# A change to a kernel

A Trainium2 kernel in raw Bass. Each change is traced through the code before it is run; then its result is given, and at the end why.

## The inputs

From the reference program:

~~~python
D_MODEL = 1024
BATCH = 1
SEQ = 512
DEPTH = 1
D_MIX = D_MODEL
A_WIDTH = D_MIX // 4
A_GROUPS = 4
A_GROUP_DIM = A_WIDTH // A_GROUPS
A_CHUNK = 128
B_WIDTH = D_MIX // 4
B_EXPAND = 64
B_HEADS = B_WIDTH // B_EXPAND
B_KDIM = B_EXPAND
B_VDIM = B_WIDTH // B_HEADS
B_FDIM = B_HEADS * B_KDIM
B_CHUNK = 128
C_WIDTH = D_MIX - A_WIDTH - B_WIDTH
C_HEAD_DIM = 64
C_HEADS = C_WIDTH // C_HEAD_DIM
C_BLOCK = 128
COL_WIDTHS = (A_WIDTH, A_WIDTH, A_WIDTH,
              B_FDIM, B_FDIM, B_WIDTH, B_WIDTH,
              C_WIDTH, C_WIDTH, C_WIDTH, C_WIDTH, C_HEADS)
D_IN = 3 * A_WIDTH + 2 * B_FDIM + 2 * B_WIDTH + 4 * C_WIDTH + C_HEADS
NORM_EPS = 1e-6
F_FLOOR = 1e-30
DEPTH_2 = 2
GRID_W = 64
BLOCK_Q = 128
EPS = 1e-6
N_BRANCH = 4
A_HEADS = 4
A_DH = 128
A_WIDTH_2 = A_HEADS * A_DH
A_CONV = 3
B_HEADS_2 = 8
B_KV = 2
B_DH = 64
B_WIDTH_2 = B_HEADS_2 * B_DH
ROPE_THETA = 10000.0
C_HEADS_2 = 8
C_DH = 64
C_WIDTH_2 = C_HEADS_2 * C_DH
C_WIN_R = 8
C_WIN_C = 16
D_HEADS = 4
def setup_inputs(seed=0):
    out = dict(first_inputs(seed))
    for name, value in second_inputs(seed + 1).items():
        if name != "x":
            out[name + "_2"] = value
    return out
def setup_inputs(seed=0):
    import zlib
    import numpy as np
    out = dict(_drawn_inputs(seed))
    spreads = {}
    factors = {'gmlp_ln_g': 8.0,
     'gmlp_ln_b': 8.0,
     'gmlp_b_s': 2.868,
     'hgrn_onorm_g': 3.458,
     'a_norm_g_2': 6.76,
     'b_qnorm_g_2': 8.0,
     'b_knorm_g_2': 8.0,
     'c_rpb_2': 51.767,
     'd_lambda_k1_2': 3.116,
     'd_subln_g_2': 4.403,
     'norm2_g_2': 2.961,
     'final_g_2': 8.186}
    for name, (base, spread) in spreads.items():
        noise = np.random.default_rng([zlib.crc32(name.encode()), seed]).standard_normal(out[name].shape)
        drawn = base * np.exp(spread * noise) if base else spread * noise
        out[name] = jnp.asarray(drawn.astype(out[name].dtype))
    for name, factor in factors.items():
        out[name] = (out[name] * factor).astype(out[name].dtype)
    return out
~~~

## The kernel

This version passes the check below. Parts that the changes do not touch are left out, as marked.

~~~python
from contextlib import ExitStack
import numpy as np
import concourse.bass as bass
from concourse import mybir
F32 = mybir.dt.float32
F32R = mybir.dt.float32r
BF16 = mybir.dt.bfloat16
U32 = mybir.dt.uint32
ACT = mybir.ActivationFunctionType
ALU = mybir.AluOpType
AX = mybir.AxisListType.X
P = 128
SEQ = 512
NT = SEQ // P
D = 1024
KD = D // P
DEPTH = 2
EPS = 1e-6
BIG = 1e30
# ... lines 20 to 22 left out
DH = 64
SCALE = DH ** -0.5
# ... lines 25 to 34 left out
GRID_R, GRID_C = 8, 64
WIN_C = 32
NAT_KEYS = GRID_R * WIN_C
# ... lines 38 to 45 left out
GATE_ROWS = 36
SPLIT_ROWS = 64 + GATE_ROWS
GATE_BANK = 5
class Block:
    def __init__(self, name, weight, row0, kchunks, col0, cols, orient, src="h", gates=False, order=None, by_tile=False, bank0=0,
                 beside=None):
        self.name, self.weight, self.row0, self.kchunks = name, weight, row0, kchunks
        self.col0, self.cols, self.orient, self.src, self.gates = col0, cols, orient, src, gates
        if gates:
            self.banks, self.bank0, self.units = 1, GATE_BANK, [(0, kchunks)]
        else:
            self.banks, self.bank0 = NT if orient == "tok" else cols // P, bank0
            self.units = [(k, 2) for k in order or range(0, kchunks, 2)]
        self.by_tile = by_tile
        self.parts = [(col0, cols)]
        if beside:
            self.parts.append(beside)
            self.cols += beside[1]
def block1_dense():
    w, o = "w_in", "w_out"
    return {
        "FL": Block("FL", w, 0, KD, 3840, 8, "feat", gates=True),
        "BF": Block("BF", w, 0, KD, 768, 512, "feat"),
        "BI": Block("BI", w, 0, KD, 1280, 512, "tok"),
        "UV": Block("UV", w, 0, KD, 0, 512, "tok"),
        "AZ": Block("AZ", w, 0, KD, 512, 256, "tok"),
# ... lines 72 to 79 stand in the diff
FFN_COL0 = [sum(FFN_COLS[:f]) for f in range(len(FFN_COLS))]
COL2 = dict(AQ=0, AK=512, AV=1024, AO=1536, AG=2048, BQ=2064, BKV=2576, CQ=2832, CK=3344,
            CV=3856, DQ=4368, DK=4880, DV=5392, GL=5904)
def block2_dense(l):
    w = f"w_in_2:{l}"
    out = {n: Block(n, w, 0, KD, COL2[n], 512, "feat" if n in ("AQ", "AK", "CQ", "CK", "DQ", "DK") else "tok")
           for n in ("AQ", "AK", "AV", "AO", "BQ", "CQ", "CK", "CV", "DQ", "DK", "DV")}
    out["BKV"] = Block("BKV", w, 0, KD, COL2["BKV"], 256, "tok", beside=(COL2["AG"], 16))
    for b in range(4):
        for half in range(2):
            out[f"G{b}{half}"] = Block(f"G{b}{half}", w, 0, KD, COL2["GL"] + 1024 * b + 512 * half, 512, "feat")
            out[f"U{b}{half}"] = Block(f"U{b}{half}", f"w_up_{'abcd'[b]}_2:{l}", 0, 4, 512 * half, 512, "feat", "y")
    for half in range(2):
        out[f"O{half}"] = Block(f"O{half}", f"w_out_2:{l}", 0, KD, 512 * half, 512, "tok", by_tile=half == 1)
# ... lines 94 to 97 left out
        for half in range(2):
            out[f"FD{f}{half}"] = Block(f"FD{f}{half}", f"w_ffn_down_2:{l}", FFN_COL0[f], n // P, 512 * half,
                                        512, "tok", "y", by_tile=half == 1 and f == len(FFN_COLS) - 1)
    return out
ORDER1 = ["BF", "FL", "BI", "CQ", "CK", "CV", "CZ", "UV", "AZ", "O0", "O1"]
def ffn_order():
    order = ["FG0", "FU0"]
# ... lines 105 to 137 left out
class Count:
    def __init__(self):
        self.seen = {}
    def __call__(self, name, more=1):
        self.seen[name] = self.seen.get(name, 0) + more
        return self.seen[name]
    def at(self, name):
        return self.seen.get(name, 0)
# ... lines 146 to 158 left out
def diff_items():
    return [dict(kind="diff", h=h, t=t, comp=c, kmax=SEQ, head=h, q=((4 * c + h) // 2, h % 2),
# ... lines 161 to 164 left out
def keeps_k(items, g):
    rows = row_groups(items)
    return g >= 2 and rows[g][1] == rows[g - 2][1]
# ... lines 168 to 174 stand in the diff
def y_numbers(items, n):
    y0 = n.at("ys")
    n("ys", sum(weighs(it) for it in items))
# ... lines 178 to 207 left out
def build(nc, a, out):
# ... lines 209 to 214 left out
    with ctx:
# ... lines 216 to 218 left out
        merged = sb("merged", [P, NT, D])
        hH = sb("hH", [P, KD, SEQ], F32R)
        hL = sb("hL", [P, KD, SEQ], F32R)
# ... lines 222 to 229 left out
        ytok = sb("ytok", [P, NT, SEQ])
# ... lines 231 to 242 left out
        at = [0]
# ... lines 244 to 280 left out
        def view(t, off, shape):
            n = int(np.prod(shape))
            v = t[:, off:off + n]
            if len(shape) == 1:
                return v
            names = "abcd"[:len(shape)]
            kw = {names[i]: shape[i] for i in range(len(shape))}
            return v.rearrange("p (" + " ".join(names) + ") -> p " + " ".join(names), **kw)
# ... lines 289 to 291 left out
        tflat = tab[:, :]
# ... lines 293 to 296 left out
        ptflat = sbufPT[:, :, :].rearrange("p t d -> p (t d)")
# ... lines 298 to 314 left out
        bank = [ctx.enter_context(nc.psum_tensor(f"bank{i}", [P, SEQ], F32)) for i in range(8)]
        SC, TP, PV = 4, 6, 7
        scaled = [gflat[:, 1024 * i:1024 * i + 1024] for i in range(2)]
        decay = set1[:, 4096:5120]
        ke, qe = view(gflat, 0, (2, SEQ)), view(gflat, 2048, (2, SEQ))
        keT = view(gflat, 1024, (3, 2, P))
        states = view(gflat, 3072, (3, 2, DH))
        row_i, row_f, row_w, row_m = (yflat[0:GATE_ROWS, 512 * i:512 * i + 512] for i in range(4))
        q_split, k_twice, k_low = ([t[:, j, :] for t in (yH, yL)] for j in range(3))
        row_b = gflat[0:GATE_ROWS, 2560:3072]
        cq_t, sq_t, ck_t, sk_t = (view(tflat, 256 * i, (NT, DH)) for i in range(4))
# ... lines 326 to 332 stand in the diff
        squared = view(set1, 4096, (4 * NT, P))
        names = """
            x_tile0 x_tile1 x_tile2 x_tile3 ident_norm consts masks_ready landed0 landed1 landed2 w_hi w_lo groups free0 free1 free2 free3 free4 free5
            act_step dve_step gp_step
            one_set half_ready norm_sq norm_ms norm_sd rstd_ready gained_ready xn_ready xn2_ready tp_done tp_hi tp_free
            left_ready right_ready
            sc_done hi_done split_done k_low_done mx_done ex_done pt_done ptev pv_done y_done
            tab_dma0 tab_dma1 bias_dma0 bias_dma1 table_ready mask_dma v_out v_moved e_done qk_done p_done o_done hh_done
            sq_ready ms_ready sd_ready conv_done conv_tanh merged_ready merged_hi merged_lo qk_ready row_abs row_log rows_ready pad_zero logits_done rowt_done rowt_read mcol_ready
            tanh_ready ropeq_ready y_ready hid_hi hid_ready
# ... lines 343 to 349 stand in the diff
        free = [S[f"free{j}"] for j in range(GATE_BANK + 1)]
        block = ctx.enter_context(nc.Block())
        def wsrc(b, k0, kn):
            name, _, l = b.weight.partition(":")
# ... lines 354 to 357 left out
        def raw_view(u):
            b, k0, kn, _ = units[u]
            return wraw[:, u % RAW_SLOTS, 0:kn * b.cols].rearrange("p (k n) -> p k n", k=kn)
        landed_at, parts_seen = [], [0] * RAW_SLOTS
        for u, (b, _, _, _) in enumerate(units):
            parts_seen[u % RAW_SLOTS] += len(b.parts)
            landed_at.append(16 * parts_seen[u % RAW_SLOTS])
        def w_views(u):
            b, k0, kn, _ = units[u]
# ... lines 367 to 393 left out
        def _(sp):
# ... lines 395 to 397 left out
            def weight(u):
                b, k0, kn, _ = units[u]
# ... lines 400 to 420 left out
        def _(pool):
            def zeros(after):
# ... lines 423 to 425 left out
                pool.memset(k_low[1][0:DH, :].bitcast(F32), 0.0).then_inc(S["low_zero"], 1)
# ... lines 427 to 436 left out
            pool.wait_ge(S["lvl_done"], 4 * LEVELS)
            pool.dma_start(view(gflat, 0, (4, P)), a["w_sT"]).then_inc(S["gp_step"], 16)
            for i, name in enumerate(("gmlp_ln_g", "gmlp_ln_b")):
# ... lines 440 to 451 stand in the diff
                for d in range(2):
                    pool.dma_start(scan_max[4 * d:4 * d + 4, :], row_f[32 * d:32 * d + 4, :]).then_inc(S["scan_out"], 16)
                pool.wait_ge(S["scan_out"], 32 * (l + 1))
                pool.wait_ge(S["groups"], by_name[(l + 1, "AQ")].groups_end)
                for d in range(2):
                    src = bass.AP(tensor=scan_max.tensor, offset=4 * d * SEQ, ap=[[0, P], [SEQ, 4], [1, SEQ]])
                    pool.dma_start(highest[d], src).then_inc(S["scan_rows"], 16)
                for s in range(32):
                    i, (h, j, back, _, _) = 32 * l + s, scan_step(s)
                    diag = sbufS[:, i % 3, j * P:(j + 1) * P]
                    pool.wait_ge(S["e_done"], i + 1)
                    pool.affine_select(diag, diag, [[-1 if back else 1, P]], ALU.is_ge, no_weight, base=0,
                                       channel_multiplier=1 if back else -1).then_inc(S["m_done"], 1)
# ... lines 465 to 478 left out
                pool.wait_ge(S["pv_done"], 32 + 80 * l + 32)
# ... lines 480 to 492 left out
            pool.wait_ge(S["groups"], by_name[(DEPTH, "O0")].groups_end)
            pool.dma_start(final_g, bcast_rows(a["final_g_2"], D)).then_inc(S["gp_step"], 16)
        @block.tensor
        def _(pe):
            n = Count()
            unit = [0]
            def group(b, i, t, chunk=None, hidden=None):
                u = b.first_unit + i
                _, k0, kn, _ = units[u]
# ... lines 502 to 507 left out
                for kk in range(kn):
# ... lines 509 to 511 left out
                    for j in (0, 1, 2) if chunk is None else (0, 2, 1):
                        if chunk is not None and j < 2:
                            pe.wait_ge(S["tp_free" if j else "tp_hi"], chunk[j] + kk + 1)
# ... lines 515 to 518 left out
                        if b.orient == "tok":
                            mm = pe.matmul(bank[t][:, 0:b.cols], act_part[:, k, t * P:(t + 1) * P], w_part[:, kk, :],
                                           start=first, stop=last)
                        else:
                            mm = pe.matmul(bank[b.bank0 + t][:, :], w_part[:, kk, t * P:(t + 1) * P], act_part[:, k, :],
                                           start=first, stop=last)
                mm.then_inc(S["groups"], 1)
            def dense(l, name, fresh=0, between=None, start=0, stop=None, each=None, hidden=None,
# ... lines 527 to 531 left out
                for i, (_, kn) in list(enumerate(b.units))[start:stop]:
                    chunk += kn
                    if fresh and not (by_chunk and i == 0):
                        pe.wait_ge(S["tp_free"], chunk)
                    if gated is not None:
                        pe.wait_ge(S["merged_lo"], gated + chunk - n.at("tp"))
# ... lines 538 to 546 left out
            def transposes(src, chunks, ready, count, each=0, halves=True, banks=None):
                if count:
                    pe.wait_ge(S[ready], n(ready, count))
                for k in chunks if isinstance(chunks, tuple) else range(chunks):
                    if each:
                        pe.wait_ge(S[ready], n(ready, each))
                    i = n("tp") - 1
                    n("tp_hi", int(halves))
                    if i >= TR_BANKS:
                        pe.wait_ge(S["tp_free"], i - TR_BANKS + 1)
                    dst = bank[banks[k] if banks else SC + i % TR_BANKS]
                    for t in range(NT):
                        mm = pe.transpose(dst[:, t * P:(t + 1) * P], src[:, t, k * P:(k + 1) * P],
                                          ident[:, :])
                    mm.then_inc(S["tp_done"], 1)
            def normed(l, name, last=None, late_right=False):
                b = by_name[(l, name)]
                c0, h0 = n.at("tp"), n.at("tp_hi")
                left, right = n.at("xn_ready"), n.at("xn2_ready")
                for sem, count in (("tp", KD), ("tp_hi", KD), ("xn_ready", NT), ("xn2_ready", NT)):
# ... lines 567 to 598 left out
                for t in range(b.banks):
                    if t:
                        pe.wait_ge(S["tp_free"], c0 + t + 2)
# ... lines 602 to 605 left out
                    if t == 1:
                        for tt in range(NT):
                            mm = turn(7, tt)
                        mm.then_inc(S["tp_done"], 1)
                dense(l, name, KD, start=1)
            def softmax(items, v, side):
# ... lines 612 to 615 left out
                pe.wait_ge(S["tp_free"], n.at("tp"))
                pe.wait_ge(S["low_zero"], n("low_zero"))
                for s in range(max(len(items) + 3, len(side))):
                    if s < len(items):
# ... lines 620 to 624 left out
                        kmax, dst = it["kmax"], bank[SC + i % 2]
                        tok = slice(it["t"] * P, (it["t"] + 1) * P)
# ... lines 627 to 633 left out
                        mm = pe.matmul(dst[:, 0:kmax], q_split[slot][:, tok], k_low[slot][:, keys], start=False,
                                       stop=kind != "fox")
                        if kind == "fox":
                            pe.matmul(dst[:, 0:kmax], row_sel[0:SPLIT_ROWS, it["h"]:it["h"] + 1].to_broadcast(
                                [SPLIT_ROWS, P]), row_nm[0:SPLIT_ROWS, 0:kmax], start=False, stop=True)
                            mm = pe.matmul(dst[:, kmax - P:kmax], ident16[:, :], causal16[:, :], start=False, stop=True,
                                           skip_group_check=True)
                        mm.then_inc(S["sc_done"], 1)
# ... lines 642 to 645 left out
                    if 2 <= s < len(items) + 2 and weighs(items[s - 2]):
# ... lines 647 to 649 left out
                        elif by_feature(kind):
                            pe.wait_ge(S["p_scaled"], n("p_scaled"))
# ... lines 652 to 655 left out
                        for c in range(it["kmax"] // P):
                            mm = pe.transpose(bank[TP][:, c * P:(c + 1) * P], sbufS[:, y % 3, c * P:(c + 1) * P],
                                              ident[:, :])
                        mm.then_inc(S["pt_done"], 1)
                    if 3 <= s < len(items) + 3 and weighs(items[s - 3]) and not by_feature(kind):
                        it, y = items[s - 3], nth_y[s - 3]
                        pe.wait_ge(S["ptev"], y + 1)
                        if y >= 1:
                            pe.wait_ge(S["y_done"], y)
                        nk = it["kmax"] // P
                        c0, w = it["v"]
                        for c in range(nk):
                            mm = pe.matmul(bank[PV][:, 0:w], sbufPT[:, y % 2, c * P:(c + 1) * P],
                                           v[:, c, c0:c0 + w],
                                           start=c == 0, stop=c == nk - 1)
                        mm.then_inc(S["pv_done"], 1)
            def head_values(it, y, v):
# ... lines 673 to 680 stand in the diff
                                       weights[:, :, c * P:(c + 1) * P], start=c < 2, stop=c >= 2)
                else:
                    for t in range(NT):
                        for c in range(2):
                            half = slice(DH * c, DH * c + DH)
                            mm = pe.matmul(bank[PV][half, t * P:(t + 1) * P], nat_values(t, c)[:, c0:c0 + w],
                                           weights[:, t, c * P:(c + 1) * P], start=True, stop=True)
                mm.then_inc(S["pv_done"], NT)
# ... lines 689 to 695 left out
            def mlstm(l, side):
                i0 = 32 * l
                for s in range(36):
# ... lines 699 to 710 left out
                    if s in SCAN_VALUES:
# ... lines 712 to 721 left out
                        for sj in srcs:
                            mm = pe.matmul(dst[:, 0:P + 1], pmat[:, back, sj, t * P:(t + 1) * P],
                                           v1a[:, sj, h, :], start=sj == srcs[0], stop=sj == srcs[-1])
                        mm.then_inc(S["o_done"], 1)
            def hgrn_keys():
                pe.wait_ge(S["ke_ready"], 1)
                for m in range(3):
                    for g in range(2):
                        mm = pe.transpose(bank[TP + m // 2][:, (2 * (m % 2) + g) * P:(2 * (m % 2) + g + 1) * P],
                                          ke[:, g, m * P:(m + 1) * P], ident[:, :])
                    mm.then_inc(S["keT_done"], 1)
            def hgrn_updates():
                pe.wait_ge(S["keT_read"], 2)
                for m in range(3):
                    for g in range(2):
                        mm = pe.matmul(bank[SC + m // 2][:, (2 * (m % 2) + g) * P:(2 * (m % 2) + g + 1) * P],
                                       keT[:, m, g, :], vi[:, m, g * P:(g + 1) * P], start=True, stop=True)
                    mm.then_inc(S["upd_done"], 1)
            def hgrn_level(lev):
                def level():
# ... lines 742 to 747 left out
                    for pair in (0, 2):
                        if lev:
                            pe.wait_ge(S["lvl_used"], 4 * (lev - 1) + pair + 2)
                        for m in range(NT):
                            tok = slice(m * P, (m + 1) * P)
                            for h in (pair, pair + 1):
                                r = slice(DH * (h % 2), DH * (h % 2) + DH)
                                mm = pe.matmul(bank[SC + h][:, tok], kl[r, h // 2, tok], ql[r, h // 2, tok],
                                               start=True, stop=True)
                                if m == NT - 1:
                                    mm.then_inc(S["lvl_done"], 1)
# ... lines 759 to 765 left out
            def hgrn_across():
                for pair in (0, 2):
                    for m in range(1, NT):
                        for h in (pair, pair + 1):
                            r = slice(DH * (h % 2), DH * (h % 2) + DH)
                            mm = pe.matmul(bank[SC + h][:, m * DH:(m + 1) * DH], qe[r, h // 2, m * P:(m + 1) * P],
                                           states[r, m - 1, h // 2, :], start=False, stop=m == NT - 1,
                                           skip_group_check=True)
                            if m == NT - 1:
                                mm.then_inc(S["ho_done"], 1)
            def gmlp():
                pe.wait_ge(S["vn_ready"], 1)
                pe.wait_ge(S["tp_free"], n.at("tp"))
                for g in range(4):
                    mm = pe.matmul(bank[TP + g // 2][:, (g % 2) * 256:(g % 2) * 256 + 256],
                                   gflat[:, g * P:(g + 1) * P], vv[:, :, g * DH:(g + 1) * DH], start=True, stop=True)
                    mm.then_inc(S["mix_done"], 1)
# ... lines 783 to 788 left out
            dense(0, "CZ", each={(i, 1): hgrn_level(4 + i) for i in range(4)})
            dense(0, "UV", stop=1, each={(0, 0): hgrn_within, (0, 1): hgrn_across})
            for name in ("CQ", "CK", "CV"):
                evacuated(by_name[(0, name)])
# ... lines 793 to 801 stand in the diff
            dense(0, "O0", 6, gated_part, each={(2, 1): lambda: transposes(merged, (0, 1), "y_ready", 1)})
            dense(0, "O1")
            for l in range(DEPTH):
                L = l + 1
# ... lines 806 to 809 left out
                def logit_rows(i):
                    if i == 0:
                        evacuated(B("BKV")[0])
                        for t in range(NT):
                            mm = pe.transpose(bank[GATE_BANK][0:SPLIT_ROWS, t * P:(t + 1) * P],
                                              gate_tok[:, t, 0:SPLIT_ROWS], ident[:, :])
                        mm.then_inc(S["logits_done"], 1)
                dense(L, "BQ", between=logit_rows)
                def row_columns(i):
                    if i == 0:
                        pe.wait_ge(S["rows_ready"], l + 1)
                        for t in range(NT):
                            for w, row in enumerate((row_w, row_m)):
                                mm = pe.transpose(bank[TP][:, (2 * t + w) * GATE_ROWS:(2 * t + w + 1) * GATE_ROWS],
                                                  row[:, t * P:(t + 1) * P], ident[0:GATE_ROWS, 0:GATE_ROWS])
                        mm.then_inc(S["rowt_done"], 1)
# ... lines 826 to 833 left out
                pe.wait_ge(S["tp_free"], n.at("tp"))
# ... lines 835 to 878 left out
        def _(act):
# ... lines 880 to 884 left out
            def split(u):
                if u >= len(units):
                    return
                b, k0, kn, _ = units[u]
# ... lines 889 to 949 left out
            def hi_chunks(chunks, dst, scale, banks=None):
                for k in chunks if isinstance(chunks, tuple) else range(chunks):
                    i = n("tp") - 1
                    act.wait_ge(S["tp_done"], n("tp_done"))
                    src = bank[banks[k] if banks else SC + i % TR_BANKS]
                    A(dst[:, k, :], src[:, :], ACT.Copy, scale=scale(k)).then_inc(S["tp_hi"], 1)
            def turned_hi(columns=False):
                act.wait_ge(S["y_done"], n.at("ys"))
                for k in range(4):
# ... lines 959 to 963 left out
                    hi.then_inc(S["tp_hi"], 1)
# ... lines 965 to 972 left out
            def gates(side, s):
                if s < len(side) and side[s]:
# ... lines 975 to 977 left out
                    if i == 3 and b.name[0] == "G":
                        half = int(b.name[2])
                        ready(b, t)
                        A(gbuf[:, t, half * SEQ:(half + 1) * SEQ], bank[t][:, :], ACT.Tanh, scale=0.5).then_inc(
                            free[t], 1)
            def second_k(items, g, k):
                ki, half = row_groups(items)[g][1]
                A(k_twice[g % 2][DH:P, :], k[DH * half:DH * half + DH, ki, :], ACT.Copy).then_inc(S["hi_done"], 1)
            def split_rows(items, g, q, k, blocks=(), after=None):
# ... lines 987 to 993 left out
                else:
                    act.wait_ge(S["sc_done"], n.at("items") - len(items) + NT * (g - 1))
                ins = A(q_split[g % 2][r, :], q[r, qi, :], ACT.Copy,
                        scale=1.0 if items[0]["kind"] in ("nat", "diff") else SCALE)
# ... lines 998 to 1008 left out
            def softmax(items, side, q=None, k=None, extra=None):
# ... lines 1010 to 1012 left out
                for s in range(max(len(items) + 5, len(side))):
                    if s < len(items):
                        it, i, y = items[s], i0 + s, nth_y[s]
                        act.wait_ge(S["mx_done"], i + 1)
                        kmax, bias = it["kmax"], nm[:, i % 8:i % 8 + 1]
                        if weighs(it):
                            if y >= 3:
                                act.wait_ge(S["pt_done"], y - 2)
                            if y >= 8 and not (by_feature(kind) and s >= 8):
                                act.wait_ge(S["y_done"], y - 7)
                            dst, total = sbufS[:, y % 3, 0:kmax], lsum[:, y % 8:y % 8 + 1]
                        else:
                            j = first_slot(it)
                            if it["h"] >= 2:
                                act.wait_ge(S["y_done"], nth_y[0] + j + 1)
                            dst, total = first_p[:, j, :], lsum0[:, j:j + 1]
                        if kind in ("nat", "diff"):
                            ins = A(dst, dst, ACT.Exp, bias=bias, scale=-1.0, accum_out=total)
                        else:
                            ins = A(dst, bank[SC + i % 2][:, 0:kmax], ACT.Exp, bias=bias, accum_out=total)
                        ins.then_inc(S["ex_done"], 1)
                    if 2 <= s < len(items) + 2 and weighs(items[s - 2]):
# ... lines 1035 to 1042 stand in the diff
                            turned = sbufPT[:, y % 2, 0:it["kmax"]]
# ... lines 1044 to 1051 stand in the diff
                    if kind == "fox" and s % NT == 1 and NT <= s < len(items) - NT:
                        second_k(items, s // NT + 1, k)
                    if kind == "diff" and 5 <= s < len(items) + 5 and weighs(items[s - 5]):
                        it, y = items[s - 5], nth_y[s - 5]
                        act.wait_ge(S["y_done"], y + 1)
                        c = 4 * it["t"] + it["h"]
                        A(squared[:, c, :], ytok[:, it["t"], it["y"]:it["y"] + P], ACT.Square,
# ... lines 1059 to 1063 left out
            for t in range(NT):
# ... lines 1065 to 1067 left out
                if t == 1:
                    act.wait_ge(S["rstd_ready"], 1)
                    A(xn[:, 0, SEQ:D], x[:, 0, SEQ:D], ACT.Copy, scale=rstd[:, 0:1]).then_inc(S["xn2_ready"], 1)
# ... lines 1071 to 1083 left out
            def gate_exp(i):
                if i == 0:
                    act.wait_ge(S["z_ready"], 1)
                    A(gflat[:, 1024:2048], gflat[:, 0:1024], ACT.Exp, scale=-1.0).then_inc(S["ez_ready"], 1)
# ... lines 1088 to 1103 left out
            def chunk_decays(i):
# ... lines 1105 to 1108 left out
                elif i == 2:
                    act.wait_ge(S["keT_done"], 3)
                    A(gflat[:, 1024:1536], bank[TP][:, :], ACT.Copy).then_inc(S["keT_read"], 1)
                    A(gflat[:, 1536:1792], bank[PV][:, 0:256], ACT.Copy).then_inc(S["keT_read"], 1)
# ... lines 1113 to 1121 left out
            for h in range(4):
                act.wait_ge(S["ho_done"], h + 1)
                A(o_flat.rearrange("p (m h d) -> p m h d", m=NT, h=4)[:, :, h, :],
                  bank[SC + h][:, 0:NT * DH].rearrange("p (m d) -> p m d", m=NT), ACT.Copy).then_inc(S["ho_read"], 1)
            tanh_out[0], tanh0 = gelu_tanh, len(taken)
            def gelu(b, t):
                act.wait_ge(S["gin2"], n("gin2"))
                scratch_free()
                A(gelu_tanh[:, len(taken) % 2, :], cube[:, t % 2, :], ACT.Tanh, scale=GELU_C).then_inc(
                    S["tanh_ready"], 1)
                taken.append((b, t))
            def gated_mlp(s):
# ... lines 1134 to 1143 left out
                if b.name == "AZ" and i == 3:
                    ready(b, t)
                    tanh_half(b, t, slice(0, 256))
# ... lines 1147 to 1152 left out
                    n("sq_ready", 2)
                elif s == uv_end + 11:
                    act.wait_ge(S["ms_ready"], n("ms_ready"))
# ... lines 1156 to 1163 stand in the diff
            dense(0, "O0", between=late_chunks)
            def left_squares(i):
                if i == 1:
# ... lines 1167 to 1169 left out
            def both_squares(t):
                act.wait_ge(free[t], by_name[(0, "O1")].nth[t] + 1)
                mean_square(x[:, t, SEQ:D], ss[:, t:t + 1])
# ... lines 1173 to 1187 left out
            for l in range(DEPTH):
# ... lines 1189 to 1200 left out
                def conv_tanh(i):
                    slot = (n("conv_done") - 1) % 2
                    act.wait_ge(S["conv_done"], n.at("conv_done"))
                    A(sbufPT[:, slot, :], sbufS[:, slot, :], ACT.Tanh, scale=0.5).then_inc(S["conv_tanh"], 1)
                def bkv_evac(b, t):
# ... lines 1206 to 1210 left out
                    A(v2b[:, t, :], bank[t][:, P:2 * P], ACT.Copy).then_inc(free[t], 1)
# ... lines 1212 to 1240 left out
                def av_between(i):
                    if i == 1:
                        conv_tanh(4)
                        for k in range(4):
                            c = n("tp") - 1
                            act.wait_ge(S["tp_done"], n("tp_done"))
                            A(q2[:, k, :], bank[SC + c % TR_BANKS][:, :], ACT.Copy).then_inc(S["tp_free"], 1)
# ... lines 1248 to 1263 left out
                for s in range(36):
                    if s < 32:
# ... lines 1266 to 1273 left out
                        A(sbufS[:, i % 3, lo:hi], highest[back][:, h, lo:hi], ACT.Exp, bias=wcol[:, col:col + 1],
                          scale=-1.0).then_inc(S["e_done"], 1)
# ... lines 1276 to 1358 left out
        def _(dve):
            n = Count()
            V = nc.vector
            def then(ins):
                ins.then_inc(S["dve_step"], 1)
                dve.wait_ge(S["dve_step"], n("dve_step"))
# ... lines 1365 to 1457 left out
            def lo_chunks(chunks, hi, lo, scale, banks=None):
                for k in chunks if isinstance(chunks, tuple) else range(chunks):
                    i = n("tp") - 1
                    dve.wait_ge(S["tp_hi"], n("tp_hi"))
                    src = bank[banks[k] if banks else SC + i % TR_BANKS]
                    V.scalar_tensor_tensor(out=lo[:, k, :], in0=src[:, :], scalar=scale(k),
                                           in1=hi[:, k, :].bitcast(F32), op0=ALU.mult, op1=ALU.subtract).then_inc(
                        S["tp_free"], 1)
            def turned_lo(columns=False):
                for k in range(4):
                    n("tp")
                    dve.wait_ge(S["tp_hi"], n("tp_hi"))
# ... lines 1470 to 1472 left out
                    V.tensor_tensor(lo, y, hi, ALU.subtract).then_inc(S["tp_free"], 1)
# ... lines 1474 to 1508 left out
            def split_rows(items, g, q, k):
                (qi, half), (ki, _) = row_groups(items)[g]
                r, other = slice(DH * half, DH * half + DH), slice(DH * (1 - half), DH * (1 - half) + DH)
# ... lines 1512 to 1540 left out
            def softmax(l, items, side, q=None, k=None, extra=None):
                i0 = n("items", len(items)) - len(items)
                nth_y = y_numbers(items, n)
                a0 = n.at("a_ready")
                kind = items[0]["kind"]
                for s in range(max(len(items) + 4, len(side) + 1)):
                    if 4 <= s < len(items) + 4 and weighs(items[s - 4]) and not by_feature(kind):
                        it, y = items[s - 4], nth_y[s - 4]
                        w, r = it["v"][1], rs[:, y % 4:y % 4 + 1]
                        j = first_slot(it)
                        total = lsum0[:, j:j + 1] if it["comp"] else lsum[:, y % 8:y % 8 + 1]
# ... lines 1552 to 1564 stand in the diff
                        if kind == "diff" and it["comp"] == 0 and it["t"] == 0:
                            dve.wait_ge(S[f"tab_dma{it['h'] % 2}"], n(f"tab{it['h'] % 2}", 16))
                        if i >= 8:
                            dve.wait_ge(S["ex_done"], i - 7)
                        dve.wait_ge(S["sc_done"], i + 1)
                        if kind in ("nat", "diff"):
                            if weighs(it):
                                if y >= 3:
                                    dve.wait_ge(S["pt_done"], y - 2)
                                biased = sbufS[:, y % 3, 0:kmax]
# ... lines 1575 to 1585 left out
                        else:
                            V.tensor_reduce(lowest, bank[SC + i % 2][:, 0:kmax], AX, ALU.max, negate=True).then_inc(
                                S["mx_done"], 1)
                    if 1 <= s <= len(items) and by_feature(kind):
# ... lines 1590 to 1593 left out
                        V.tensor_scalar(p, p, r, None, ALU.mult).then_inc(S["p_scaled"], 1)
# ... lines 1595 to 1605 left out
                    if s % NT == 2 and NT < s < len(items) - NT:
                        split_rows(items, s // NT + 1, q, k)
                    if kind == "nat" and s % NT in (0, 3) and s // NT + 1 < HEADS:
                        nat_table(s // NT + 1, (0,) if s % NT == 0 else (1, 2))
# ... lines 1610 to 1617 stand in the diff
                        b, u, _ = side[s]
                        split(b.first_unit + u + LOOK)
            def merge(l, br, half):
                gate = by_name[(l, f"G{br}{half}")]
                def evac(b, t):
                    evacuated(gate, t)
                    cols = slice(half * SEQ, (half + 1) * SEQ)
                    if br == 0:
                        V.scalar_tensor_tensor(out=merged[:, t, cols], in0=gbuf[:, t, cols], scalar=1.0,
# ... lines 1627 to 1635 left out
            def gated_lo(half):
                def between(i):
                    if i == 0:
                        for t in range(NT):
                            dve.wait_ge(S["merged_hi"], n("merged_hi"))
                            k = NT * half + t
                            V.scalar_tensor_tensor(out=hL[:, k, :], in0=merged[:, t, half * SEQ:(half + 1) * SEQ],
                                                   scalar=0.5, in1=hH[:, k, :].bitcast(F32), op0=ALU.mult,
                                                   op1=ALU.subtract).then_inc(S["merged_lo"], 1)
# ... lines 1645 to 1660 left out
            def constants_part(i):
                if i == 1:
# ... lines 1663 to 1674 left out
                    V.tensor_tensor(lb, lbt, lbt, ALU.subtract).then_inc(S["lam_dot"], 1)
# ... lines 1676 to 1775 left out
            def hgrn_states():
                dve.wait_ge(S["upd_done"], 3)
                for m in range(3):
                    for g in range(2):
                        for half in range(2):
                            r = slice(DH * half, DH * half + DH)
                            c0 = (2 * (m % 2) + g) * P + DH * half
# ... lines 1783 to 1835 left out
            def gated_mlp(s):
                v_g, _, mean = per_group(v_f, v_f, st32c[:, 0:16], 16)
                o_g, _, r_g = per_group(o_flat, o_flat, st32b[:, 0:16], 16)
# ... lines 1839 to 1857 left out
                elif s == uv_end + 5:
                    then(V.tensor_scalar(st32c[:, 0:16], st32c[:, 0:16], 1.0 / DH, None, ALU.mult))
                    V.tensor_tensor(v_g, v_g, mean, ALU.subtract).then_inc(S["ms_ready"], 1)
# ... lines 1861 to 1876 left out
                elif s == uv_end + 16:
                    V.tensor_tensor(merged[:, :, 256:512], merged[:, :, 256:512],
                                    o_flat.rearrange("p (t d) -> p t d", t=NT), ALU.mult).then_inc(S["y_ready"], 1)
                elif s == uv_end + 17:
                    then(V.tensor_tensor(vv, vv, gflat[:, 512:768].unsqueeze(1).to_broadcast([P, NT, 256]), ALU.mult))
                elif s == uv_end + 19:
                    V.tensor_tensor(vv, vv, gflat[:, 768:1024].unsqueeze(1).to_broadcast([P, NT, 256]),
# ... lines 1884 to 1891 stand in the diff
                        evacuated(by_name[(0, "AZ")], t)
                    dve.wait_ge(S["mix_done"], 4)
                    for g in range(4):
                        tmp = view(sflat, 256 * g, (NT, DH))
# ... lines 1896 to 1899 left out
                        dst = merged[:, :, g * DH:(g + 1) * DH]
                        ins = V.scalar_tensor_tensor(out=dst, in0=tmp, scalar=0.5, in1=dst, op0=ALU.mult, op1=ALU.mult)
                    ins.then_inc(S["y_ready"], 1)
# ... lines 1903 to 1907 left out
            def gained_rows(t):
                ready(o1, t)
                V.tensor_tensor(x[:, t, SEQ:D], x[:, t, SEQ:D], bank[t][:, :], ALU.add).then_inc(free[t], 1)
                evacuated(o1, t)
                V.tensor_tensor(gained[:, t, :], x[:, t, SEQ:D], yflat[:, SEQ:D], ALU.mult).then_inc(
# ... lines 1913 to 1937 left out
            for l in range(DEPTH):
# ... lines 1939 to 1997 left out
                def conv_silu(c):
                    dve.wait_ge(S["conv_tanh"], n("conv_tanh"))
                    dst, _, h = heads[c]
# ... lines 2001 to 2135 left out
                    V.tensor_tensor(z, z, r, ALU.mult).then_inc(S["y_ready"], 1)
# ... lines 2137 to 2179 left out
                    V.tensor_tensor(z, z, r, ALU.mult).then_inc(S["y_ready"], 1)
# ... lines 2181 to 2242 left out
    nat = np.where(inside[:, ::-1], f(0), f(-BIG)).astype(f)
    tok = np.arange(SEQ)
# ... lines 2245 to 2300 left out
~~~

## The check

Each version is built for the chip and then run in the instruction-level simulator with its race detector on. The run must end, and the outputs must be finite and agree with the reference within bounds. A version can fail by a data race, a semaphore race, a deadlock, NaN or inf, wrong values, a read of memory that it has not written, or a refusal by the build. The simulator fills memory that was never written with NaN and refuses most reads of bytes that still belong to an earlier tile. The race detector takes semaphore waits and drains, with what follows from them, as order. Queue order serves between TensorE's matmuls and transposes, except in the row-tile case below; on another engine it does not order a compute instruction's write after an earlier compute instruction's read, whatever the distance. It also counts as data races, when nothing orders them, two engines on one PSUM bank and 32-partition quadrant, reads included; two matmuls from different row tiles of one tiling mode into one bank and quadrant; and two Pool instructions in which different Q7 cores both read or both write the same 16 partitions, the cores being counted from each operand's start partition. A wait on an engine's compute instruction covers its earlier compute instructions. Most reads of SBUF or PSUM bytes last written under another tensor's name are refused, padding included.

## Change 1, to the kernel above

~~~diff
--- before.py
+++ after.py
@@ -72,8 +72,8 @@
         "CQ": Block("CQ", w, 0, KD, 1792, 512, "feat"),
         "CK": Block("CK", w, 0, KD, 2304, 512, "feat"),
         "CV": Block("CV", w, 0, KD, 2816, 512, "tok"),
-        "CZ": Block("CZ", w, 0, KD, 3328, 512, "tok"),
-        "O0": Block("O0", o, 0, KD, 0, 512, "tok", order=(4, 6, 2, 0)),
+        "CZ": Block("CZ", w, 0, KD, 3328, 512, "feat"),
+        "O0": Block("O0", o, 0, KD, 0, 512, "tok", order=(2, 4, 6, 0)),
         "O1": Block("O1", o, 0, KD, 512, 512, "tok", by_tile=True),
     }
 FFN_COLS = [256] + [512] * 5
@@ -168,7 +168,7 @@
 def weighs(it):
     return not (it["kind"] == "diff" and it["comp"] == 0)
 def by_feature(kind):
-    return kind in ("gqa", "nat")
+    return kind in ("fox", "gqa", "nat")
 def feature_rows(it):
     own = DH * (it["h"] % 2)
     return slice(own, own + DH), slice(DH - own, 2 * DH - own), it["h"] // 2
@@ -326,7 +326,7 @@
         rope_c, rope_s = gflat[:, 3072:3584], gflat[:, 3584:4096]
         pmat = view(mflat, 0, (2, 4, SEQ))
         def head_weights(kind):
-            return view(tflat, 0, (NT, SEQ)) if kind == "gqa" else view(ptflat, 0, (NT, NAT_KEYS))
+            return view(ptflat, 0, (NT, NAT_KEYS)) if kind == "nat" else view(tflat, 0, (NT, SEQ))
         gained = view(gflat, 0, (NT, SEQ))
         final_g = gflat[:, 0:D]
         first_p = view(set1, 0, (2 * NT, SEQ))
@@ -343,7 +343,7 @@
             z_ready ez_ready ln_ready lb_ready d_ready ed_ready lvl_ready lvl_done lvl_used
             ke_ready keT_done keT_read upd_done st_ready ho_done ho_read late gin gsq gin2 sq_taken
             vn_ready mix_done lam_dot lam_exp out_done a_ready y_squared low_zero
-            scan_out scan_rows m_done p_scaled half_moved
+            scan_out scan_rows m_done p_scaled half_moved y_zero
         """.split()
         S = {n: ctx.enter_context(nc.semaphore(n)) for n in names}
         landed = [S["landed0"], S["landed1"], S["landed2"]]
@@ -440,12 +440,16 @@
                 pool.dma_start(gflat[:, 512 + 256 * i:768 + 256 * i], bcast_rows(a[name][0], 256)).then_inc(
                     S["gp_step"], 16)
             pool.dma_start(view(gflat, 1024, (4, P)), a["keep4"]).then_inc(S["gp_step"], 16)
+            pool.wait_ge(S["ho_done"], 4)
+            pool.wait_ge(S["low_zero"], 1)
+            pool.memset(ytok[:, :, 0:P], 0.0).then_inc(S["y_zero"], 1)
+            pool.wait_ge(S["y_zero"], 1)
             for g, (_, (ki, half)) in list(enumerate(row_groups(fox_items())))[2:]:
                 r = slice(DH * half, DH * half + DH)
                 pool.wait_ge(S["hi_done"], g + 1)
                 pool.tensor_tensor(k_low[g % 2][r, :], k2[r, ki, :], k_twice[g % 2][r, :].bitcast(F32),
                                    ALU.subtract).then_inc(S["k_low_done"], 1)
-            pool.wait_ge(S["y_ready"], 1)
+            pool.wait_ge(S["y_done"], 32)
             pool.dma_start(yflat[:, 0:D], bcast_rows(a["final_norm_g"], D)).then_inc(S["gp_step"], 16)
             for l in range(DEPTH):
                 pool.wait_ge(S["rows_ready"], l + 1)
@@ -673,8 +677,14 @@
                 kind, (c0, w) = it["kind"], it["v"]
                 weights = head_weights(kind)
                 pe.wait_ge(S["ptev"], y + 1)
-                pe.wait_ge(S["y_done"], y + 1 - NT)
-                if kind == "gqa":
+                if y >= NT:
+                    pe.wait_ge(S["y_done"], y + 1 - NT)
+                if kind == "fox":
+                    own, other, _ = feature_rows(it)
+                    for c, half in ((0, own), (1, other), (3, own), (2, other)):
+                        mm = pe.matmul(bank[PV][half, c * P:SEQ].rearrange("p (t q) -> p t q", t=NT - c),
+                                       v[:, c, c0:c0 + w], weights[:, c:NT, c * P:(c + 1) * P], start=c < 2, stop=c >= 2)
+                elif kind == "gqa":
                     for c in range(NT):
                         half = slice(DH * (c % 2), DH * (c % 2) + DH)
                         mm = pe.matmul(bank[PV][half, :].rearrange("p (t q) -> p t q", t=NT), v[:, c, c0:c0 + w],
@@ -793,9 +803,9 @@
             pe.wait_ge(S["masks_ready"], 1)
             pe.wait_ge(S["ho_read"], 4)
             softmax(fox_items(), v2, fox_side)
-            pe.wait_ge(S["y_done"], n.at("ys"))
-            transposes(merged, (4, 5, 6, 7), None, 0)
             transposes(merged, (2, 3), "y_ready", 1)
+            n("tp", 4)
+            n("tp_hi", 4)
             def gated_part(i):
                 if i == 0:
                     gmlp()
@@ -1035,8 +1045,9 @@
                         it, y = items[s - 2], nth_y[s - 2]
                         act.wait_ge(S["pt_done"], y + 1)
                         if by_feature(kind):
-                            act.wait_ge(S["pv_done"], y - it["t"])
-                            turned = head_weights(kind)[:, it["t"], :]
+                            if y >= NT:
+                                act.wait_ge(S["pv_done"], y - it["t"])
+                            turned = head_weights(kind)[:, it["t"], 0:it["kmax"]]
                         else:
                             if y >= 2:
                                 act.wait_ge(S["pv_done"], y - 1)
@@ -1044,8 +1055,9 @@
                         A(turned, bank[TP][:, 0:it["kmax"]], ACT.Copy).then_inc(S["ptev"], 1)
                     if by_feature(kind) and s >= 7 and s % NT == 3:
                         own, other, g = feature_rows(items[s - 4])
+                        tokens = slice(P if kind == "fox" else 0, SEQ)
                         act.wait_ge(S["pv_done"], nth_y[s - 4] + 1)
-                        A(ytok[own, g, :], bank[PV][other, :], ACT.Copy).then_inc(S["half_moved"], 1)
+                        A(ytok[own, g, tokens], bank[PV][other, tokens], ACT.Copy).then_inc(S["half_moved"], 1)
                     gates(side, s)
                     if s % NT == (0 if kind in ("fox", "diff") else 1) and NT <= s < len(items) - NT:
                         split_rows(items, s // NT + 1, q, k)
@@ -1156,8 +1168,11 @@
                     A(st32, st32, ACT.Sqrt).then_inc(S["sd_ready"], 1)
             softmax(fox_items(), fox_side, q2, k2, gated_mlp)
             tanh_out[0] = sbufPT
-            hi_chunks((4, 5, 6, 7), hH, lambda k: 0.5)
             hi_chunks((2, 3), hH, lambda k: 0.5)
+            act.wait_ge(S["y_done"], n.at("ys"))
+            for j in range(4):
+                n("tp")
+                A(hH[:, 4 + j, :], merged[:, j, SEQ:D], ACT.Copy, scale=0.5).then_inc(S["tp_hi"], 1)
             def late_chunks(i):
                 if i == 2:
                     hi_chunks((0, 1), hH, lambda k: 0.5)
@@ -1552,13 +1567,8 @@
                         src = bank[PV][:, 0:w]
                         dve.wait_ge(S["pv_done"], y + 1)
                         then(V.reciprocal(r, total))
-                        if kind == "fox":
-                            dst = merged[:, it["t"], SEQ + it["y"]:SEQ + it["y"] + w]
-                            V.scalar_tensor_tensor(out=dst, in0=src, scalar=r, in1=dst, op0=ALU.mult,
-                                                   op1=ALU.mult).then_inc(S["y_done"], 1)
-                        else:
-                            dst = ytok[:, it["t"], it["y"]:it["y"] + w]
-                            V.tensor_scalar(dst, src, r, None, ALU.mult).then_inc(S["y_done"], 1)
+                        dst = ytok[:, it["t"], it["y"]:it["y"] + w]
+                        V.tensor_scalar(dst, src, r, None, ALU.mult).then_inc(S["y_done"], 1)
                     if s < len(items):
                         it, i, y = items[s], i0 + s, nth_y[s]
                         kmax, lowest = it["kmax"], nm[:, i % 8:i % 8 + 1]
@@ -1610,8 +1620,15 @@
                     if by_feature(kind) and s >= 7 and s % NT == 3:
                         own, _, g = feature_rows(items[s - 4])
                         dve.wait_ge(S["half_moved"], n("half_moved"))
-                        V.tensor_tensor(ytok[own, g, :], ytok[own, g, :], bank[PV][own, :], ALU.add).then_inc(
-                            S["y_done"], NT)
+                        if kind == "fox":
+                            if s == 7:
+                                dve.wait_ge(S["y_zero"], 1)
+                            then(V.tensor_tensor(ytok[own, g, :], ytok[own, g, :], bank[PV][own, :], ALU.add))
+                            z = merged[own, g, SEQ:D]
+                            V.tensor_tensor(z, z, ytok[own, g, :], ALU.mult).then_inc(S["y_done"], NT)
+                        else:
+                            V.tensor_tensor(ytok[own, g, :], ytok[own, g, :], bank[PV][own, :], ALU.add).then_inc(
+                                S["y_done"], NT)
                     if extra:
                         extra(s)
                     if s < len(side) and side[s] and side[s][2] == 1:
@@ -1884,8 +1901,13 @@
                                     ALU.add).then_inc(S["vn_ready"], 1)
             softmax(0, fox_items(), fox_side, q2, k2, gated_mlp)
             tanh_out[0] = sbufPT
-            lo_chunks((4, 5, 6, 7), hH, hL, lambda k: 0.5)
             lo_chunks((2, 3), hH, hL, lambda k: 0.5)
+            for j in range(4):
+                n("tp")
+                dve.wait_ge(S["tp_hi"], n("tp_hi"))
+                V.scalar_tensor_tensor(out=hL[:, 4 + j, :], in0=merged[:, j, SEQ:D], scalar=0.5,
+                                       in1=hH[:, 4 + j, :].bitcast(F32), op0=ALU.mult, op1=ALU.subtract).then_inc(
+                    S["tp_free"], 1)
             def gated_part(i):
                 if i == 1:
                     for t in range(NT):
~~~

### Trace

1. Hunks in order.
 - `CZ` becomes "feat"; the `O0` order becomes (2, 4, 6, 0).
 - `by_feature` gains fox.
 - `head_weights("fox")` becomes `tflat` as (NT, SEQ).
 - New semaphore `y_zero`.
 - Pool: waits on `ho_done` and `low_zero`, a memset of `ytok[:, :, 0:P]`, and the `yflat` load gated on `y_done` 32.
 - PE `head_values`: triangular fox matmuls in bank 7 and a guarded `y_done` wait.
 - PE tail: the full `y_done` wait and the transposes of chunks 4..7 go; counts advance by 4.
 - ACT: guarded `pv_done`, a `kmax` slice, a half move limited to tokens 128..511, and direct writes of `hH[:, 4+j, :]`.
 - DVE: fox per-item branch removed, feature-major finish added, direct `hL[:, 4+j, :]`.

2. CZ layout. With "feat", the printed dense branch puts feature chunk t in `bank[b.bank0 + t]`, banks 0..3, while hgrn levels use 4..7. Four banks of 512 columns match the old size. The evacuation lines are left out; a bankwise evacuation gives `merged[feature, t, SEQ + token]`. Head h owns chunk h//2 and rows 64*(h%2), which is what `merged[own, g, SEQ:D]` addresses.

3. Fox matmuls. For query tile t, kmax is (t+1)*128 by the causal slice `dst[:, kmax - P:kmax]`. ACT writes `[:, t, 0:kmax]`. Chunk c reads `weights[:, c:NT, c*P:(c+1)*P]`; for c=3 that is t=3 only, columns 384..511, and for c=1 t=1..3. Every tile read was written. Output width is (4-c)*128: 512, 384, 128, 256, matching `c * P:SEQ`.
 Could accumulation miss a start? Own: c=0 starts all 512 columns, c=3 adds to 384..511. Other: c=1 starts 128..511, c=2 adds to 256..511. The Trainium skill's PSUM page gives the clearing as bank × 32-partition quadrants written; own and other are different quadrant pairs, so neither start harms the other. Each operand contracts 128 rows, so there are no differing row tiles.

4. Unwritten tokens. Other-half columns 0..127 are not written for the head, and the ACT copy skips them. Does DVE then read something unwritten? It adds `ytok[own, g, :]`, whose 0..127 are the memset zeros: all g, all partitions, once, and each (own, g) is used once by eight heads. DVE waits `y_zero` 1 at s=7, before its first add; later heads inherit that. ACT's columns 128..511 do not overlap the memset.

5. Loop trips. Head 0: ptev reaches 4 from ACT at s=5. The call site of `head_values` is left out; PE's last step for an item is s=34 and the matching step after four items is s=6. `pv_done` +4. ACT at s=7 waits `nth_y[3] + 1` = 4, copies, `half_moved` 1; DVE adds, waits through `then`, multiplies, `y_done` +4. Head 1: y=7, PE waits `y_done` 4, which follows both readers of bank 7. Middle head 4: y=19, waits 16. Last: s=35 lies in ACT's 37 trips and DVE's 37; `y_done` 32.
 Is `tflat` rewritten too early? At y=4, t=0, ACT waits `pv_done` 4; at y=31 it waits 28. Each is the end of the previous head. For y<4 there is no previous head, so skipping the wait is sound there.

6. Softmax scaling. By-feature DVE code scales p at 1<=s<=32, and PE waits `p_scaled` in the `elif by_feature(kind)` branch. The branch above it is left out. The `lsum` slot wait is skipped at s>=8; ACT's exp at s waits `mx_done` s+1, which DVE issues after scaling item s-2, so the slot of item s-8 has been read. `sbufS` reuse waits `pt_done` y-2, unchanged.

7. Does any wait cycle arise? ACT at s=7 issues exp and the transposed copy before the half move; PE needs only ptev 4. DVE issues `mx_done` for item 7 before waiting `half_moved`. Pool waits `ho_done` 4, produced by `hgrn_across` before fox, and its own `low_zero`. Its `k_low` work comes afterwards and depends on `hi_done`. No edge returns.

8. The PE tail lost its `y_done` 32 wait. Could transposes enter bank 7 while DVE reads it? `normed` advances tp by KD=8, so chunks 2,3 have i=8,9. TR_BANKS is left out; with 2 or 4 they take banks 4,5, with 3 banks 6,4. None is bank 7. The last score and transposed banks are free because PE passed ptev 32, after ACT's exp 32 and copy. Chunks 0,1 have i=14,15 and wait `tp_free` at least 11 with four banks, which comes after ACT's `y_done` 32 wait. `gmlp`, on banks 6 and 7, waits `tp_free` 14.

9. Counts. PE tp is 10 after two chunks, 14 after the skip; `tp_hi` also moves by 4. ACT posts `tp_hi` four times without consuming `tp_done`; PE posts none there, so 9, 10 then 11, 12 agree. DVE posts four `tp_free`. `O0` order 2, 4, 6, 0 with base 8 needs 10, 12, 14, 16: the order in which chunks become ready.

10. Direct hH writes. Could ACT overwrite hH while PE reads it for UV or AZ? The preceding `hi_chunks((2, 3))` waits `tp_done` for transposes issued after all fox-side groups; matmuls complete in program order per the TensorE page. DVE's hL write waits `tp_hi`, which follows that. `merged[:, :, SEQ:D]` is finished at `y_done` 32. Scalar 0.5 on both halves makes high plus low equal 0.5*merged.

11. ytok's older bytes. The Pool load into `yflat[:, 0:D]` used to wait `y_ready` 1, the last read of `o_flat`. If `o_flat` or a gelu scratch lay in ytok, the memset and the ACT moves would damage it. The definitions of `yflat`, `o_flat`, `cube` and `gelu_tanh` are left out, so this stays undecided. The new load itself waits `y_done` 32, after every fox access of ytok.

12. tflat's older bytes. Rope tables occupy its first 1024 columns and are written on omitted lines; an early write, or scratch placed there, would collide with fox weights. No printed line shows either. Gqa already uses the same view as a matmul operand, so its shape and engine use are legal.

13. Weighing. Counts, bank ownership and triangular accumulation all close. The riskiest printed access is the DVE add over `ytok[own, g, 0:128]`, closed by `dve.wait_ge(S["y_zero"], 1)` at s=7. The remaining exposure is the placement of scratch in ytok and tab, which would show as a data race or as wrong values. The printed lines point to a pass.

Verdict before the run: it passes the check (chance of passing: 66 in 100).

### Result

The version passed the check.

## Why change 1 passed

A near version failed with a data race:

~~~text
RaceCondition: Serialization hazard (Pool instruction with Q7 core 0 writing SBUF partitions 64-79 then Pool instruction with Q7 core 4 writing SBUF partitions 64-79): the earlier instruction is Pool instruction #8 and engine Pool is only synchronized with Pool instructions through #7 when the current instruction issues; two Q7 cores both reading, or both writing, the same 16 SBUF partitions at the same time can corrupt data and hang the Pool engine (seen on trn2 hardware). Make the Pool engine wait for the earlier instruction's completion before it issues the current one.
Earlier instruction:
[cut]
~~~

From that version to this one:

~~~diff
--- before.py
+++ after.py
@@ -442,5 +442,7 @@
             pool.dma_start(view(gflat, 1024, (4, P)), a["keep4"]).then_inc(S["gp_step"], 16)
             pool.wait_ge(S["ho_done"], 4)
+            pool.wait_ge(S["low_zero"], 1)
             pool.memset(ytok[:, :, 0:P], 0.0).then_inc(S["y_zero"], 1)
+            pool.wait_ge(S["y_zero"], 1)
             for g, (_, (ki, half)) in list(enumerate(row_groups(fox_items())))[2:]:
                 r = slice(DH * half, DH * half + DH)
~~~

The easiest place to break was the new full-width Pool write `pool.memset(ytok[:, :, 0:P], 0.0)`. The message states the deciding rule: two Q7 cores must not write the same 16 partitions unless the Pool engine waits for the earlier instruction. Cores are counted from the operand's start.

The memset starts at partition 0, so core 4 writes partitions 64-79. An earlier Pool write starting at partition 64 gives those partitions to core 0. That is the reported pair. The earlier one, Pool instruction #8, is likely a zeroing memset near `k_low[1][0:DH, :]`; its own line is not printed. `pool.wait_ge(S["low_zero"], 1)` waits for the memset that posts `low_zero` and covers earlier Pool instructions. The near version lacks it, and its `ho_done` wait did not supply the order.

The second added line, `pool.wait_ge(S["y_zero"], 1)`, guards the mirrored pair: the memset's core 4, then core 0 of a `k_low[g % 2][r, :]` subtraction whose `r` starts at 64. The near run stopped at the first pair, so a version without only this wait is not run.

In the earlier kernel no full-width memset stood here. Subtractions with `r` starting at 0 and 64 cover disjoint 64-partition halves.

On a chip. No chip run of this version is shown, and a pass in the simulator leaves that open.

The trace in hindsight. The forecast was right, but the trace never tested the risk that the near run exposes. Step 4 checked the memset only against the DVE add and the ACT copy, not against other Pool instructions, and step 7 read the `low_zero` wait only as a possible deadlock.

Step 13 is false: "The riskiest printed access is the DVE add". The Pool memset is riskier; without its neighbouring waits it raced. The step's "remaining exposure" is incomplete for the same reason, since it names only the placement of scratch in `ytok` and `tab`. The counts `y_done` 32, `tp` 14 and the O0 needs of 10, 12, 14, 16 recompute.

Steps 2, 5, 6, 8, 9, 11 and 12 rested partly on left-out lines: the CZ evacuation, the `head_values` call, the branch above `p_scaled`, `TR_BANKS`, dense's base, and the placements in `ytok` and `tflat`. The pass settles those doubts for the simulator only.

To carry over. When a change adds a Pool memset over all 128 partitions among Pool operations that start at partition 64, work out each operand's Q7 cores from its start partition. Then look for a Pool wait on completion both before and after the new instruction.
